# A change to a kernel

A Trainium2 kernel in raw Bass. Each change is traced through the code before it is run; then its result is given, and at the end why.

## The inputs

From the reference program:

~~~python
D_MODEL = 1024
BATCH = 1
SEQ = 256
DEPTH = 1
LRU_WIDTH = 1024
LRU_HEADS = 16
LRU_HEAD_DIM = LRU_WIDTH // LRU_HEADS
LRU_CONV = 4
LRU_C = 8.0
HYENA_WIDTH = 1024
HYENA_ORDER = 2
HYENA_CONV = 3
FILTER_EMB = 33
FILTER_BANDS = (FILTER_EMB - 1) // 2
FILTER_HIDDEN = 64
DECAY_FAST = 0.3
DECAY_SLOW = 1.5
DECAY_TARGET = 1e-2
N_BRANCHES = 2
IN_COLS = 2 * LRU_WIDTH + (HYENA_ORDER + 1) * HYENA_WIDTH + N_BRANCHES * D_MODEL
N_EXPERTS = 16
CAPACITY_FACTOR = 2
D_FF_EXPERT = 2 * D_MODEL
EPS = 1e-6
DEPTH_2 = 2
CHUNK = 64
N_MEM = 256
HEAD_DIM = 64
A_HEADS = 6
A_WIDTH = A_HEADS * HEAD_DIM
A_DECAY_LORA = 32
A_ICLR_LORA = 32
A_VRES_LORA = 32
A_GATE_LORA = 64
A_GN_EPS = 64e-5
A_PROJ = 3 * A_WIDTH + A_DECAY_LORA + A_ICLR_LORA + A_GATE_LORA
B_HEADS = 6
B_WIDTH = B_HEADS * HEAD_DIM
B_PREV_CHUNKS = 8
B_BAND = (B_PREV_CHUNKS + 1) * CHUNK
REL_MAX = 256
N_REL = CHUNK - 1 + REL_MAX + 1
C_GROUPS = 4
C_GROUP_DIM = 64
C_WIDTH = C_GROUPS * C_GROUP_DIM
X_HEADS = 4
def setup_inputs(seed=0):
    out = dict(first_inputs(seed))
    for name, value in second_inputs(seed + 1).items():
        if name != "x":
            out[name + "_2"] = value
    return out
def setup_inputs(seed=0):
    import zlib
    import numpy as np
    out = dict(_drawn_inputs(seed))
    spreads = {}
    factors = {'g_mix': 3.905,
     'lru_b_r': 8.0,
     'lru_b_i': 8.0,
     'conv_b_b': 8.0,
     'filt_b1': 5.806,
     'filt_b2': 2.816,
     'filt_freq': 8.0,
     'g_ffn': 3.399,
     'g_final': 4.459,
     'a_k_k_2': 8.0,
     'a_gn_b_2': 6.207,
     'b_q_gain_2': 5.756,
     'b_k_gain_2': 5.164,
     'norm_cross_2': 4.269,
     'norm_mem_2': 2.908,
     'x_q_gain_2': 4.378,
     'x_k_gain_2': 4.433}
    for name, (base, spread) in spreads.items():
        noise = np.random.default_rng([zlib.crc32(name.encode()), seed]).standard_normal(out[name].shape)
        drawn = base * np.exp(spread * noise) if base else spread * noise
        out[name] = __import__('jax').numpy.asarray(drawn.astype(out[name].dtype))
    for name, factor in factors.items():
        out[name] = (out[name] * factor).astype(out[name].dtype)
    return out
~~~

## The kernel

This version passes the check below. Parts that the changes do not touch are left out, as marked.

~~~python
import math
from contextlib import ExitStack
import numpy as np
import concourse.bass as bass
from concourse import mybir
F32 = mybir.dt.float32
F32R = mybir.dt.float32r
ALU = mybir.AluOpType
ACT = mybir.ActivationFunctionType
AXX = mybir.AxisListType.X
P = 128
T = 256
TT = T // P
D = 1024
KD = D // P
SLOT = 2048
RING = 4
ERING = 16
# ... lines 19 to 25 left out
AW = 384
HP = AW // P
# ... lines 28 to 35 left out
    cols, at = {}, 0
# ... lines 37 to 51 left out
    cols, at = {}, 0
# ... lines 53 to 96 left out
    tt = np.linspace(0.0, 1.0, T, dtype=f4)[:, None]
# ... lines 98 to 100 left out
    lo, hi = math.log(1e-2) / 1.5, math.log(1e-2) / 0.3
# ... lines 102 to 111 left out
    after = []
# ... lines 113 to 129 left out
        self.banks, self.sems, self.reader, self.count, self.at = banks, sems, [], [], {}
# ... lines 131 to 139 left out
    def was_read(self, eng, key):
        g = self.at[key]
        eng.wait_ge(self.sems[self.reader[g]], self.count[g])
    def claim(self, pe, key):
        g = self.at[key]
        assert g == self.next, (key, g, self.next)
        self.next += 1
        if g >= 4 and self.reader[g - 4]:
            pe.wait_ge(self.sems[self.reader[g - 4]], self.count[g - 4])
        return self.banks[g % 4]
# ... lines 150 to 172 left out
def small_plan():
    plan = []
    def add(reader, *key):
        plan.append((key, reader))
# ... lines 177 to 181 left out
        for kind in range(2):
# ... lines 183 to 200 left out
    for tt in range(TT):
# ... lines 202 to 205 left out
    for l in range(LAYERS):
        add("act", "norm", f"norm_ffn1{l}")
        if l == 0:
            add("act", "norm", "g_final")
# ... lines 210 to 217 stand in the diff
            for it in range(2):
                add("dve", "score", l, h, it)
        for h in range(6):
            add("act", "prob_tr", l, h)
# ... lines 222 to 236 stand in the diff
        turned(0, "abkv")
        for tt in range(TT):
            for x, r in (("A", "dve"), ("AT", "dve"), ("mean", "dve"), ("P2", "act"), ("P2T", "act"), ("BT", "dve"),
# ... lines 240 to 271 left out
def program(nc, A, out):
    ctx = ExitStack()
    with ctx:
# ... lines 275 to 281 left out
        def S(name):
            if name not in sems:
                sems[name] = ctx.enter_context(nc.semaphore(name))
            return sems[name]
        PCOL, npc = param_columns()
        CCOL, ncc = constant_columns()
        par = sb("par", [P, npc])
# ... lines 289 to 291 left out
        sq = sb("sq", [P, KD, T])
        rstd = sb("rstd", [P, T])
        tiny = sb("tiny", [P, 64])
        seam = sb("seam", [P, 64])
        v_first = sb("v_first", [P, HP, T])
# ... lines 297 to 302 left out
        scr, halves = shared("scr", SCR, [("halves", [P, 2 * KD * T])])
# ... lines 304 to 306 left out
        def at(kib, *shape, parts=P):
            n = math.prod(shape)
            v = scr[0:parts, int(kib * 256):int(kib * 256) + n]
            assert kib * 256 + n <= SCR
            names = " ".join("abcd"[:len(shape)])
            return v if len(shape) == 1 else v.rearrange(
                f"p ({names}) -> p {names}", **{k: s for k, s in zip("abcd", shape)})
        def pc(name, i=0, lo=0, hi=P):
            return par[lo:hi, PCOL[name] + i:PCOL[name] + i + 1]
        def cst(name, n):
            return con[:, CCOL[name]:CCOL[name] + n]
        ident, ones, bones = cst("ident", P), cst("ones", P), cst("bones", P)
        eps_col = con[:, CCOL["eps"]:CCOL["eps"] + 1]
        gneps_col = con[:, CCOL["gneps"]:CCOL["gneps"] + 1]
        plan, MOE, after = stream_plan()
# ... lines 322 to 339 left out
        XB = Banks(small_plan(), psx, x_read)
# ... lines 341 to 345 left out
        def x_ready(eng, *key):
            eng.wait_ge(x_done, XB.at[key] + 1)
            return XB.bank(key)
# ... lines 349 to 370 left out
        def m2(bank):
            return bank[:, :].rearrange("p (m t) -> p m t", m=2)
        def tri(bank, n=P):
            return bank[:, 0:HP * n].rearrange("p (q n) -> p q n", q=HP)
# ... lines 375 to 408 left out
        wr = v_first[:, 0, 0:KD * EXPERTS].rearrange("p (k e) -> p k e", k=KD)
        mem, mem_sq, rmem = at(40, KD, T), at(22, 2, 2, T), at(31, T)
        mem_n, kv_w = (x, sq), at(32, SLOT)
        kv_st, k_sq, k_rs, k_gain = at(26, 512), at(28, 2, T), at(30, T), at(15.75, LAYERS, 2)
        kv = nc.dram_tensor("kv", (LAYERS, 8, P, 512), F32, kind="Internal").ap()
        sg, fa = at(0, 2, 2, T), at(4, 2, 2, T)
# ... lines 415 to 439 stand in the diff
        xprob, xpT, xo = at(40, 8, T), at(48, 4, 2, T), at(56, 8, T)
        vdn, vup, vtmp = at(92.5, HP, 32), at(93, AW, parts=32), at(94.5, T, parts=32)
# ... lines 442 to 452 left out
        def _(pe):
            act_halves = (h_hi, h_lo)
            def done(ins):
                ins.then_inc(x_done, 1)
# ... lines 457 to 497 left out
            def dense(key, rhs=act_halves, g=None, ready=None, middle=None):
                b = m2(DB.claim(pe, key))
                w = cut(slot_of(key), k=KD)
                by_piece = g is not None or ready is not None
                tiles = [(m, k) for k in range(KD) for m in range(2)] if by_piece else [
                    (m, k) for m in range(2) for k in range(KD)]
                for m, k in tiles:
                    if g is not None and m == 0 and k % 2 == 0:
                        pe.wait_ge(h_ready, 4 * NORMS.index(g) + k // 2 + 1)
                    if ready and m == 0 and k % 2 == 0:
                        pe.wait_ge(S(ready[0]), ready[1] + k // 2 + 1)
                    if m == 0 and k == KD // 2:
                        rest_cut(slot_of(key))
                    if middle and (m, k) == (1, 0):
                        middle()
                    c = slice(m * P, (m + 1) * P)
                    first = (m, k) == (0, 0) if by_piece else k == 0
                    mm = three(b[:, m, :], [v[:, k, c] for v in w], [v[:, k, :] for v in rhs],
                               first, k == KD - 1, skip_group_check=by_piece)
                mm.then_inc(slots_done, 1)
# ... lines 518 to 778 left out
                    for e in range(2):
                        expert(pair, e, keys)
# ... lines 781 to 803 stand in the diff
                for k in range(KD):
                    c = slice(k * P, (k + 1) * P)
# ... lines 806 to 814 left out
                pe.wait_ge(S("qk_ready"), l + 1)
# ... lines 816 to 838 left out
                pe.wait_ge(S("pooled"), l + 1)
                pe.wait_ge(S(f"att_in{l}"), 32)
# ... lines 841 to 873 stand in the diff
                        src = {"a": al, "b": be, "k": kt, "v": ts[:, 6:9, :]}[x_]
                        if tt == 0 and x_ == "v":
                            pe.wait_ge(S("v_made"), l + 1)
                        elif tt == 0:
                            pe.wait_ge(S("rw_scaled"), 4 * l + "abk".index(x_) + 1)
# ... lines 879 to 918 left out
                def mix_out_part(i, ks, flag, first=False, last=False):
# ... lines 920 to 923 left out
                    pe.wait_ge(S(flag), l + 1)
# ... lines 925 to 932 left out
                for tt in range(TT):
# ... lines 934 to 970 left out
                    if tt == 0:
                        pe.wait_ge(S("rw_scaled"), 4 * l + 4)
# ... lines 973 to 1119 left out
        def _(act):
            def read(ins):
                ins.then_inc(x_read["act"], 1)
            def copy(o, i):
                return act.activation(o, i, ACT.Copy)
# ... lines 1125 to 1273 left out
            for i in range(4):
                x_made(act, "w_o", None, i)
                two = slice(2 * i, 2 * i + 2)
                act.activation(router_sq[:, two, :], x[:, two, :], ACT.Square).then_inc(sq_ready, 1)
# ... lines 1278 to 1287 left out
            for tt in range(TT):
                for i in range(2):
                    b = x_ready(act, "h_tok", tt, i)
                    read(act.activation(h_tok[:, tt, i * 512:(i + 1) * 512], b[:, :], ACT.Copy,
                                        scale=token_rs[:, tt:tt + 1]))
            act.wait_ge(S("mem_summed"), 1)
            act.activation(rmem, psd[1][:, 0:T], ACT.Sqrt, bias=eps_col, scale=1.0 / D).then_inc(S("mem_rooted"), 1)
# ... lines 1295 to 1297 left out
            def expert(pair, e, keys):
# ... lines 1299 to 1302 left out
                    copy(actT[:, :, :], psd[0][:, :].rearrange("p (b n) -> p b n", b=4)).then_inc(S("actT"), 1)
                    act.wait_ge(S("kv_made"), 2 * pair + e + 1)
                    if keys:
                        act.activation(k_sq, m2(psd[0]), ACT.Square).then_inc(S("k_squared"), 1)
                    act.wait_ge(S("kv_stage_free"), 32 * pair + 16 * e + 16)
                    copy(kv_st, psd[0][:, :]).then_inc(S("kv_read"), 1)
                    act.wait_ge(slots_done, PAIR * pair + first + ESLOTS)
                    copy(ye[:, 0, :], psd[2][:, :]).then_inc(S("ye_ready"), 1)
                    if keys:
                        act.wait_ge(S("k_summed"), 2 * pair + e + 1)
                        act.activation(k_rs, psd[1][:, 0:T], ACT.Sqrt, bias=eps_col,
                                       scale=1.0 / 256).then_inc(S("k_root"), 1)
# ... lines 1315 to 1325 left out
            def from_moe():
                q = 4 * NORMS.index("norm_ffn10")
                banks = [m2(XB.bank(("moe_acc", i))) for i in range(4)]
                for i in range(4):
# ... lines 1330 to 1332 left out
                    for m in range(2):
                        k = 2 * i + m
                        ins = act.activation(h_hi[:, k, :], banks[i][:, m, :], ACT.Copy, scale=seam_gain[:, k:k + 1])
                    ins.then_inc(S("act_hi_cut"), 1)
                prime(cutter, dense0)
                for i in range(4):
                    act.wait_ge(h_ready, q + i + 1)
                    for m in range(2):
                        k = 2 * i + m
                        ins = act.activation(late_sq[:, k, :], banks[i][:, m, :], ACT.Square,
                                             scale=seam_weight[:, k:k + 1])
                    ins.then_inc(sq_ready, 1)
                cut_ahead(cutter, dense0)
                for i in range(4):
                    XB.was_read(act, ("moe_acc", i))
                    two = slice(2 * i, 2 * i + 2)
                    act.activation(sq[:, two, :], x[:, two, :], ACT.Square).then_inc(S("final_sq"), 1)
                b = x_ready(act, "norm", "norm_ffn10")
                read(act.activation(rstd[:, :], b[:, 0:T], ACT.Sqrt, bias=seam_eps, scale=1.0 / D))
            for l in range(LAYERS):
# ... lines 1353 to 1357 left out
                    cutter.upto(slot_of(first))
                    late_norm(f"norm_ffn1{l}", "ffn2", l - 1, first)
                ffn("ffn1", l)
# ... lines 1361 to 1379 stand in the diff
                for hd in range(6):
                    act.wait_ge(S("score_max"), 6 * l + hd + 1)
                    for it, (lo_, hi_) in enumerate(((0, P), (P, AW))):
                        act.activation(prob[:, hd, lo_:hi_], prob[:, hd, lo_:hi_], ACT.Exp,
                                       bias=tiny[:, 2 * hd + it:2 * hd + it + 1],
                                       accum_out=tiny[:, 12 + 2 * hd + it:13 + 2 * hd + it])
                    act.drain().then_inc(S("score_exp"), 1)
                for hd in range(6):
                    b = x_ready(act, "prob_tr", l, hd)
                    read(copy(probT[:, hd, :, :], tri(b)))
                for q in range(HP):
                    b = x_ready(act, "att", l, q)
                    read(copy(ycat[:, 3 + q, :], b[:, 0:T]))
                b = m2(x_ready(act, "pool", l))
# ... lines 1394 to 1428 stand in the diff
                        read(copy(ab[:, :, 0:64], tri(b).rearrange("p q (h n) -> p (q h) n", h=2)))
                    elif x_ == "k":
                        read(copy(km[:, :, :], tri(b)))
                    else:
                        read(copy(v_tm[:, tt, :], b[:, 0:AW]))
# ... lines 1434 to 1436 left out
                def gn_square(tt):
                    act.wait_ge(S("y_mean"), 2 * l + tt + 1)
                    act.activation(yc2.rearrange("p (q t) -> p q t", q=HP), yy[:, :, tt * P:(tt + 1) * P],
                                   ACT.Square).then_inc(S("yc_sq"), 1)
                def gn_root(tt):
                    b = x_ready(act, "var", l, tt)
                    read(act.activation(tiny[:, 6 * tt:6 * tt + 6], b[:, 0:6], ACT.Sqrt, bias=gneps_col,
                                        scale=1.0 / 64))
                for x_ in "akv":
                    turned(0, x_)
                for tt in range(TT):
                    for name, dst in (("P2", "P2"), ("P2T", "P2T"), ("P4", "P4"), ("P4T", "P4T"), ("P8", "P2"),
# ... lines 1449 to 1460 left out
                        if tt == 0 and name == "P4T":
                            copy(h_hi[:, 3:8, :], ycat[:, 3:8, :]).then_inc(S("mix_rest_hi"), 1)
# ... lines 1463 to 1470 left out
                def mix_hi(tt):
                    tok = slice(tt * P, (tt + 1) * P)
                    act.wait_ge(S("mix_made"), 2 * l + tt + 1)
                    copy(h_hi[:, 0:3, tok], ycat[:, 0:3, tok]).then_inc(S("mix_hi"), 1)
# ... lines 1475 to 1480 left out
                for i in range(4):
                    cut_ahead(cutter, (("x_q", l), i))
                    DB.was_read(act, (("x_q", l), i))
                    act.activation(sqq[:, 2 * i:2 * i + 2, :], xq[:, 2 * i:2 * i + 2, :],
                                   ACT.Square).then_inc(S("x_sq"), 1)
# ... lines 1486 to 1502 left out
        def _(dve):
            def read(ins):
                ins.then_inc(x_read["dve"], 1)
            def dread(ins):
                ins.then_inc(d_read["dve"], 1)
            def tt_(o, a, b, op):
                return dve.tensor_tensor(o, a, b, op)
            def cut_weights(j, n, half):
# ... lines 1511 to 1513 left out
                tt_(w_lo[j % 2][:, c], ring[n % RING][:, c], w_hi[j % 2][:, c].bitcast(F32),
                    ALU.subtract).then_inc(lo_cut, 1)
# ... lines 1516 to 1521 left out
            def low(src, hi, lo, i, flag):
                two = slice(2 * i, 2 * i + 2)
                cut_act(src[:, two, :], hi[:, two, :], lo[:, two, :]).then_inc(S(flag), 1)
            def cut_acts(src, flag=None, pieces_=range(4)):
# ... lines 1526 to 1529 left out
                if flag:
                    dve.drain().then_inc(S(flag), 1)
# ... lines 1532 to 1793 left out
            for i in range(4):
# ... lines 1795 to 1798 left out
                for k in (2 * i, 2 * i + 1):
                    ins = dve.tensor_scalar(h[:, k, :], x[:, k, :], pc("g_ffn", k), None, ALU.mult)
                ins.then_inc(h_ready, 1)
# ... lines 1802 to 1839 left out
            dve.reciprocal(rmem, rmem).then_inc(S("mem_root"), 1)
# ... lines 1841 to 1877 left out
            def from_moe():
                q = 4 * NORMS.index("norm_ffn10")
                banks = [m2(XB.bank(("moe_acc", i))) for i in range(4)]
                for i in range(4):
                    pieces[0] += 1
                    dve.wait_ge(S("act_hi_cut"), pieces[0])
                    for m in range(2):
                        k = 2 * i + m
                        ins = dve.scalar_tensor_tensor(out=h_lo[:, k, :], in0=banks[i][:, m, :],
                                                       scalar=seam_gain[:, k:k + 1], in1=h_hi[:, k, :].bitcast(F32),
                                                       op0=ALU.mult, op1=ALU.subtract)
                    ins.then_inc(h_ready, 1)
# ... lines 1890 to 1895 left out
                dve.reciprocal(rstd[:, :], rstd[:, :])
                dve.drain()
            from_moe()
            for l in range(LAYERS):
                ffn("ffn1", l, f"norm_mix{l}", (("mix_in", l), 0))
                def project(i):
# ... lines 1902 to 1923 stand in the diff
                    dve.wait_ge(S("score_exp"), 6 * l + hd + 1)
                    dve.reciprocal(tiny[:, 40 + 2 * hd:42 + 2 * hd], tiny[:, 12 + 2 * hd:14 + 2 * hd])
                    dve.drain()
                    for it, (lo_, hi_) in enumerate(((0, P), (P, AW))):
                        j = 40 + 2 * hd + it
                        dve.tensor_scalar(prob[:, hd, lo_:hi_], prob[:, hd, lo_:hi_], tiny[:, j:j + 1], None, ALU.mult)
                    dve.drain().then_inc(S("prob"), 1)
                for hd in range(6):
# ... lines 1932 to 1938 left out
                    for it, (lo_, hi_) in enumerate(((0, P), (P, AW))):
                        dve.tensor_reduce(tiny[:, 24 + 2 * hd + it:25 + 2 * hd + it], prob[:, hd, lo_:hi_], AXX, ALU.max)
                    dve.drain()
                    dve.tensor_scalar(tiny[:, 2 * hd:2 * hd + 2], tiny[:, 24 + 2 * hd:26 + 2 * hd], -1.0, None, ALU.mult)
# ... lines 1943 to 1989 stand in the diff
                def masked(tt, name, n=64):
                    for p in range(2):
                        b = tri(x_ready(dve, name, l, tt, p), n)
                        for dst, mk in {"A": (("Aoff", "off32"), ("A", "low16")), "AT": (("AT", "up16"),),
                                        "BT": (("BT", "up32"),), "CT": (("CT", "upi32"),),
                                        "DT": (("DT", "upi32"),)}[name]:
                            ins = tt_(MATS[dst][p], b, mask(mk, n), ALU.mult)
# ... lines 1997 to 2007 left out
                def gn_centre(tt):
                    tok = slice(tt * P, (tt + 1) * P)
# ... lines 2010 to 2014 left out
                def gn_spread(tt):
# ... lines 2016 to 2019 left out
                    dve.tensor_copy(spread, sd.unsqueeze(2).broadcast_to([P, 6, 64])).then_inc(S("gn_spread"), 1)
                def gn_finish(tt):
                    tok = slice(tt * P, (tt + 1) * P)
# ... lines 2023 to 2025 left out
                    tt_(ycat[:, 0:3, tok], ycat[:, 0:3, tok], bonus_out[:, :, tok], ALU.add).then_inc(S("mix_made"), 1)
                def mix_lo(tt):
                    tok = slice(tt * P, (tt + 1) * P)
# ... lines 2029 to 2045 left out
                for tt in range(TT):
                    tok = slice(tt * P, (tt + 1) * P)
# ... lines 2048 to 2061 left out
                    if tt == 0:
                        for j in range(HP):
                            ins = dve.scalar_tensor_tensor(out=bonus_in[:, j, :], in0=r_[:, j, :],
                                                           scalar=pc(f"a_r_k{l}", j), in1=k_[:, j, :], op0=ALU.mult,
                                                           op1=ALU.mult)
                        ins.then_inc(S("rk_ready"), 1)
# ... lines 2068 to 2076 left out
                    else:
                        dve.wait_ge(S("mix_rest_hi"), l + 1)
                        tt_(h_lo[:, 3:8, :], ycat[:, 3:8, :], h_hi[:, 3:8, :].bitcast(F32),
                            ALU.subtract).then_inc(S("mix_rest"), 1)
# ... lines 2081 to 2144 left out
        def _(pool):
            def load(dst, src, flag):
                pool.dma_start(dst, src).then_inc(S(flag), 16)
# ... lines 2148 to 2197 left out
            for l in range(LAYERS):
# ... lines 2199 to 2203 left out
                load(poolw[:, :, :], A["pool_w"][l].rearrange("p (m n) -> p m n", m=2), f"att_in{l}")
                load(lora_up, A["lora_up"][l], f"lora_in{l}")
                if l:
# ... lines 2207 to 2212 stand in the diff
                pool.drain()
                src, start = up, 0
                for step, dst in ((1, wa), (2, wb), (4, wa), (8, wb)):
                    start += step
                    pool.tensor_tensor(dst[:, :, start:], src[:, :, start:], src[:, :, start - step:16 + T - step], ALU.add)
                    pool.drain()
                    tile, half = ((0, 0), (0, 1), (1, 0), (1, 1))[int(math.log2(step))]
                    r = slice(64 * half, 64 * half + 64)
                    inv_n = con[r, CCOL["invcnt"] + tile * T:CCOL["invcnt"] + (tile + 1) * T]
                    pool.tensor_tensor(sq[r, 6 + tile, :], dst[r, tile, 16:16 + T], inv_n, ALU.mult)
                    pool.drain()
                    src = dst
# ... lines 2225 to 2242 stand in the diff
                     f"kv_in{l}")
                for i in range(4):
                    load(xv[:, :, i * 256:(i + 1) * 256], kv[l, 4 + i].rearrange("p (t c) -> p t c", t=TT),
# ... lines 2246 to 2249 left out
        def _(sp):
# ... lines 2251 to 2256 left out
            sp.dma_start(par[:, :], A["params"]).then_inc(S("par_in"), 16)
            for n, (_, _, name, i) in enumerate(plan):
                slot(n, A[name][i])
            def expert_slot(s, pair):
                e8, t = 16 * pair + 8 * (s // ESLOTS), s % ESLOTS
                dst = e_ring[s % ERING]
# ... lines 2263 to 2265 left out
                else:
                    src = A["w_down"][bass.ds(e8 + t - 16, 1), :, :, :].rearrange("a i p c -> p (a i) c")
                    dst = dst.rearrange("p (i c) -> p i c", i=2)
                sp.dma_start(dst, src).then_inc(e_land[s % ERING], 16)
# ... lines 2270 to 2302 left out
            for m, (_, _, name, (l, i)) in enumerate(after):
# ... lines 2304 to 2309 left out
                dst = ring[n % RING][:, :]
                if name.endswith("_wo") and name.startswith("ffn"):
                    src = src.rearrange("i p c -> p i c")
                    dst = dst.rearrange("p (i c) -> p i c", i=2)
                elif name == "mix_in" and i == 10:
                    src, dst = src[:, 0:KD * P], dst[:, 0:KD * P]
                sp.dma_start(dst, src).then_inc(land[n % RING], 16)
# ... lines 2317 to 2319 left out
def kernel(**inputs):
# ... lines 2321 to 2332 left out
    PCOL, npc = param_columns()
# ... lines 2334 to 2347 left out
        for kind, name in enumerate(("lru_w_r", "lru_w_i")):
# ... lines 2349 to 2375 left out
    for which in ("ffn1", "ffn2"):
# ... lines 2377 to 2388 left out
~~~

## The check

Each version is built for the chip and then run in the instruction-level simulator with its race detector on. The run must end, and the outputs must be finite and agree with the reference within bounds. A version can fail by a data race, a semaphore race, a deadlock, NaN or inf, wrong values, a read of memory that it has not written, or a refusal by the build. The simulator fills memory that was never written with NaN and refuses most reads of bytes that still belong to an earlier tile.

## Change 1, to the kernel above

~~~diff
--- before.py
+++ after.py
@@ -210,8 +210,22 @@
         for i in range(4):
             add("dve", "ffn1", l, i)
         add("act", "norm", f"norm_mix{l}")
-        for i in range(3):
-            add("act", "qk_norm", l, i)
+        add("act", "kk_norm", l)
+        for i in range(2):
+            add("act", "lora", l, 0, i)
+        for tt in range(TT):
+            add("dve", "kk_tr", l, tt)
+        for kind in (1, 2):
+            for i in range(2):
+                add("act", "lora", l, kind, i)
+        add("act", "qk_norm", l)
+        if l:
+            add("act", "vdown", l)
+        for tt in range(TT):
+            add("dve", "k_tr", l, tt)
+        if l:
+            for i in range(2):
+                add("act", "vup", l, i)
         add("act", "av_tr", l, 0)
         add("act", "av_tr", l, 1)
         for h in range(6):
@@ -222,15 +236,6 @@
         for q in range(HP):
             add("act", "att", l, q)
         add("act", "pool", l)
-        for i in range(2):
-            add("act", "kk_norm", l, i)
-        for kind in range(3):
-            for i in range(2):
-                add("act", "lora", l, kind, i)
-        if l:
-            add("act", "vdown", l)
-            for i in range(2):
-                add("act", "vup", l, i)
         def turned(tt, names):
             for x in names:
                 add("dve" if x == "b" else "act", "rw_tr", l, tt, x)
@@ -415,25 +420,26 @@
         fa_hi, fa_lo = (halves[:, i * 1024:(i + 1) * 1024].rearrange("p (f i t) -> p f i t", f=2, i=2) for i in (2, 3))
         ycat, pb, ts = at(0, 8, T), at(8, NPB, T), at(29, 10, T)
         al, rt, be, kt = at(39, HP, T), at(42, HP, T), at(45, HP, T), at(48, HP, T)
-        rs3 = al
-        rq = tiny[:, 52:64]
+        rq, rkq, rkk = tiny[:, 52:64], tiny[:, 40:64], tiny[:, 12:24]
         v_tm, ab, bm, km = hx_at(8, TT, AW), at(85.5, 6, P), at(51, HP, P), at(57, HP, P)
         MATS = {n: [at(63 + 1.5 * (2 * i + p), HP, P) for p in range(2)] for i, n in enumerate(
             ("CT", "DT", "WU"))}
         MATS.update({n: [at(72 + 0.75 * (2 * i + p), HP, 64) for p in range(2)] for i, n in enumerate(
             ("A", "AT", "Aoff", "BT", "Q", "P2", "P2T", "P4", "P4T"))})
-        e1, e2, e3, kk, aa, gg, yy = (pb[:, 0:3, :], pb[:, 3:6, :], pb[:, 6:9, :], pb[:, 9:12, :],
-                                      pb[:, 12:15, :], pb[:, 15:18, :], pb[:, 18:21, :])
+        e1, e2, e3, yy = pb[:, 0:3, :], pb[:, 3:6, :], pb[:, 6:9, :], pb[:, 18:21, :]
+        kk, kk_squares, aa, v_gate = (at(72 + 3 * i, HP, T) for i in range(4))
+        kk_spread, k_spread = (at(84 + 3 * i, TT, 6, 64) for i in range(2))
+        gg = ycat[:, 0:3, :]
         MT, RT = hx_at(0, 4, HP, 64), at(88.5, HP, P)
         yc2, spread = sq[:, 0:2, :].rearrange("p a t -> p (a t)")[:, 0:AW], at(90, 6, 64)
         sqf = sq[:, :, :].rearrange("p a t -> p (a t)")
-        bonus_in, bonus_out = kk, aa
+        bonus_in, bonus_out = pb[:, 9:12, :], pb[:, 12:15, :]
         Xs = sqf[:, 704:704 + STATES * 192].rearrange("p (c q n) -> p c q n", c=STATES, q=HP)
         lora_up = at(91, AW)
         lo = ts[:, 9, :]
         rbias, prob = at(63, 6, 384), at(72, 6, 384)
         probT = at(81, 6, 3, P)
-        up, wa, wb = at(45, 2, 16 + T), at(48, 2, 16 + T), at(51, 2, 16 + T)
+        up, wa, wb = at(52.75, 2, 16 + T), at(54.875, 2, 16 + T), at(59, 2, 16 + T)
         poolw = at(90, 2, P)
         mn_hi, mn_lo = (halves[:, i * 2048:(i + 1) * 2048].rearrange("p (k t) -> p k t", k=KD) for i in (0, 1))
         xk, xv, xq = at(64, 8, T), at(80, TT, D), at(32, 8, T)
@@ -781,23 +787,67 @@
             pe.drain().then_inc(x_done, 4)
             for l in range(LAYERS):
                 ffn("ffn1", l)
-                for i in range(9):
+                def head_sums(b, col, squares):
+                    for q in range(HP):
+                        for it in range(TT):
+                            c = col + 4 * q + it
+                            mm = pe.matmul(b[:, c:c + 3:2], squares[:, q, it * P:(it + 1) * P], bones[:, 0:P:64],
+                                           start=True, stop=True)
+                    return mm
+                def roots_back(name, spread_):
+                    for tt in range(TT):
+                        b = tri(XB.claim(pe, (name, l, tt)))
+                        for q in range(HP):
+                            mm = pe.transpose(b[:, q, :],
+                                              spread_[:, tt, 2 * q:2 * q + 2, :].rearrange("p h n -> p (h n)"), ident)
+                        done(mm)
+                def lora(kind):
+                    r = (slice(0, 32), slice(32, 64), slice(64, 128))[kind]
+                    for i in range(2):
+                        b = m2(XB.claim(pe, ("lora", l, kind, i)))
+                        for m in range(2 if i == 0 else 1):
+                            c = (2 * i + m) * P
+                            mm = pe.matmul(b[:, m, :], lora_up[r, c:c + P], lo[r, :], start=True, stop=True)
+                        done(mm)
+                for i in range(10):
                     dense((("mix_in", l), i), g=f"norm_mix{l}" if i == 0 else None)
                     if i == 0:
                         norm(f"norm_mix{l}")
-                pe.wait_ge(S("qk_sq"), 3 * l + 3)
-                b = XB.claim(pe, ("qk_norm", l, 0))
-                for q in range(HP):
-                    for it in range(TT):
-                        mm = pe.matmul(b[:, 4 * q + it:4 * q + it + 3:2], sq[:, q, it * P:(it + 1) * P],
-                                       bones[:, 0:P:64], start=True, stop=True)
-                done(mm)
-                for i in range(2):
-                    b = m2(XB.claim(pe, ("qk_norm", l, 1 + i)))
-                    for m in range(2 - i):
-                        mm = pe.matmul(b[:, m, :], bones, sq[:, HP + 2 * i + m, :], start=True, stop=True)
-                    done(mm)
-                dense((("mix_in", l), 9))
+                    if i == 4:
+                        pe.wait_ge(S("kk_sq"), l + 1)
+                        done(head_sums(XB.claim(pe, ("kk_norm", l)), 0, kk_squares))
+                    if i == 6:
+                        pe.wait_ge(S(f"lora_in{l}"), 16 * (3 if l else 1))
+                        pe.wait_ge(S("lora_act"), 2 * l + 1)
+                        lora(0)
+                        pe.wait_ge(S("kk_spread"), l + 1)
+                        roots_back("kk_tr", kk_spread)
+                    if i == 7:
+                        lora(1)
+                        pe.wait_ge(S("lora_act"), 2 * l + 2)
+                        lora(2)
+                    if i == 8:
+                        pe.wait_ge(S("qk_sq"), 3 * l + 3)
+                        b = XB.claim(pe, ("qk_norm", l))
+                        head_sums(b, 12, sq[:, 0:HP, :])
+                        done(head_sums(b, 0, sq[:, HP:2 * HP, :]))
+                        if l:
+                            b = XB.claim(pe, ("vdown", l))
+                            for q in range(HP):
+                                mm = pe.matmul(b[0:32, 0:T], vdn[:, q, :], ts[:, 6 + q, :], start=(q == 0),
+                                               stop=(q == 2))
+                            done(mm)
+                    if i == 9:
+                        pe.wait_ge(S("k_spread"), l + 1)
+                        roots_back("k_tr", k_spread)
+                        if l:
+                            XB.was_read(pe, ("vdown", l))
+                            for j in range(2):
+                                b = m2(XB.claim(pe, ("vup", l, j)))
+                                for m in range(2 if j == 0 else 1):
+                                    c = (2 * j + m) * P
+                                    mm = pe.matmul(b[:, m, :], vup[:, c:c + P], vtmp, start=True, stop=True)
+                                done(mm)
                 key = (("mix_in", l), 10)
                 b, j = m2(DB.claim(pe, key)), dense_at[slot_of(key)]
                 pe.wait_ge(lo_cut, 2 * j + 2)
@@ -841,33 +891,6 @@
                 for m in range(2):
                     mm = pe.matmul(b[:, m, :], poolw[:, m, :], up[:, m, 16:16 + T], start=True, stop=True)
                 done(mm)
-                pe.wait_ge(S("kk_sq"), l + 1)
-                for i in range(2):
-                    b = m2(XB.claim(pe, ("kk_norm", l, i)))
-                    for m in range(2 if i == 0 else 1):
-                        mm = pe.matmul(b[:, m, :], bones, sq[:, 2 * i + m, :], start=True, stop=True)
-                    done(mm)
-                pe.wait_ge(S(f"lora_in{l}"), 16 * (3 if l else 1))
-                for kind, (r, n) in enumerate(((0, 32), (32, 32), (64, 64))):
-                    pe.wait_ge(S("lora_act"), 2 * l + 1 + (kind == 2))
-                    for i in range(2):
-                        b = m2(XB.claim(pe, ("lora", l, kind, i)))
-                        for m in range(2 if i == 0 else 1):
-                            c = (2 * i + m) * P
-                            mm = pe.matmul(b[:, m, :], lora_up[r:r + n, c:c + P], lo[r:r + n, :], start=True, stop=True)
-                        done(mm)
-                if l:
-                    b = XB.claim(pe, ("vdown", l))
-                    for q in range(HP):
-                        mm = pe.matmul(b[0:32, 0:T], vdn[:, q, :], ts[:, 6 + q, :], start=(q == 0), stop=(q == 2))
-                    done(mm)
-                    XB.was_read(pe, ("vdown", l))
-                    for i in range(2):
-                        b = m2(XB.claim(pe, ("vup", l, i)))
-                        for m in range(2 if i == 0 else 1):
-                            c = (2 * i + m) * P
-                            mm = pe.matmul(b[:, m, :], vup[:, c:c + P], vtmp, start=True, stop=True)
-                        done(mm)
                 rows = [slice(64 * p, 64 * p + 64) for p in range(2)]
                 def turned(tt, names):
                     for x_ in names:
@@ -1361,19 +1384,53 @@
                 first = (("mix_in", l), 0)
                 cutter.upto(slot_of(first))
                 late_norm(f"norm_mix{l}", "ffn1", l, first)
+                def lora(kind, dst, bias):
+                    for i in range(2):
+                        b = m2(x_ready(act, "lora", l, kind, i))
+                        for m in range(2 if i == 0 else 1):
+                            j = 2 * i + m
+                            ins = copy(dst[:, j, :], b[:, m, :]) if bias is None else act.activation(
+                                dst[:, j, :], b[:, m, :], ACT.Sigmoid, bias=pc(f"{bias}{l}", j))
+                        read(ins)
                 for i in range(11):
                     cut_ahead(cutter, (("mix_in", l), i))
                     if 5 <= i < 8:
                         DB.was_read(act, (("mix_in", l), i))
                         act.activation(sq[:, 2 * i - 10:2 * i - 8, :], pb[:, 2 * i:2 * i + 2, :],
                                        ACT.Square).then_inc(S("qk_sq"), 1)
+                    if i == 3:
+                        act.wait_ge(S("kk_raw"), l + 1)
+                        act.activation(kk_squares, kk, ACT.Square).then_inc(S("kk_sq"), 1)
+                    if i == 4:
+                        b = x_ready(act, "kk_norm", l)
+                        read(act.activation(rkk, b[:, 0:12], ACT.Sqrt))
+                    if i == 5:
+                        act.wait_ge(S("ts_made"), l + 1)
+                        act.activation(lo[0:32, :], lo[0:32, :], ACT.Tanh).then_inc(S("lora_act"), 1)
+                        act.activation(lo[64:128, :], lo[64:128, :], ACT.Sigmoid).then_inc(S("lora_act"), 1)
+                    if i == 6:
+                        lora(0, rt, "a_w0")
+                    if i == 7:
+                        lora(1, aa, "a_a0")
+                        lora(2, gg, None)
                     if i == 8:
-                        b = x_ready(act, "qk_norm", l, 0)
-                        read(act.activation(rq, b[:, 0:12], ACT.Sqrt, bias=eps_col, scale=1.0 / 64))
+                        b = x_ready(act, "qk_norm", l)
+                        read(act.activation(rkq, b[:, 0:24], ACT.Sqrt, bias=eps_col, scale=1.0 / 64))
+                        if l:
+                            b = x_ready(act, "vdown", l)
+                            read(copy(vtmp, b[0:32, 0:T]))
+                        act.wait_ge(S("decays"), l + 1)
+                        rate = math.exp(-0.5)
+                        act.activation(e3, be[:, :, :], ACT.Exp, scale=-rate).then_inc(S("decay_exp"), 1)
+                        act.activation(e2, kt[:, :, :], ACT.Exp, scale=rate).then_inc(S("decay_exp"), 1)
+                        act.activation(e1, kt[:, :, :], ACT.Exp, scale=-rate).then_inc(S("decay_exp"), 1)
+                    if i == 9 and l:
                         for n in range(2):
-                            b = m2(x_ready(act, "qk_norm", l, 1 + n))
-                            read(act.activation(rs3[:, 2 * n:2 + n, :], b[:, 0:2 - n, :], ACT.Sqrt, bias=eps_col,
-                                                scale=1.0 / 64))
+                            b = m2(x_ready(act, "vup", l, n))
+                            for m in range(2 if n == 0 else 1):
+                                j = 2 * n + m
+                                ins = act.activation(v_gate[:, j, :], b[:, m, :], ACT.Sigmoid, bias=pc("a_v0", j))
+                            read(ins)
                 for tt in range(TT):
                     b = x_ready(act, "av_tr", l, tt)
                     read(copy(v_tm[:, tt, :], b[:, 0:AW]))
@@ -1394,35 +1451,6 @@
                 for m in range(2):
                     ins = act.activation(ycat[:, 6 + m, :], b[:, m, :], ACT.Copy, scale=pc(f"c_pool_scale{l}", m))
                 read(ins)
-                act.wait_ge(S("kk_raw"), l + 1)
-                act.activation(sq[:, 0:3, :], kk, ACT.Square).then_inc(S("kk_sq"), 1)
-                act.activation(lo[0:32, :], lo[0:32, :], ACT.Tanh).then_inc(S("lora_act"), 1)
-                for i in range(2):
-                    b, m = m2(x_ready(act, "kk_norm", l, i)), 2 - i
-                    read(act.activation(al[:, 2 * i:2 * i + m, :], b[:, 0:m, :], ACT.Sqrt))
-                act.activation(lo[64:128, :], lo[64:128, :], ACT.Sigmoid).then_inc(S("lora_act"), 1)
-                for kind, (dst, bias) in enumerate(((rt, "a_w0"), (aa, "a_a0"), (gg, None))):
-                    for i in range(2):
-                        b = m2(x_ready(act, "lora", l, kind, i))
-                        for m in range(2 if i == 0 else 1):
-                            j = 2 * i + m
-                            ins = copy(dst[:, j, :], b[:, m, :]) if bias is None else act.activation(
-                                dst[:, j, :], b[:, m, :], ACT.Sigmoid, bias=pc(f"{bias}{l}", j))
-                        read(ins)
-                if l:
-                    b = x_ready(act, "vdown", l)
-                    read(copy(vtmp, b[0:32, 0:T]))
-                    for i in range(2):
-                        b = m2(x_ready(act, "vup", l, i))
-                        for m in range(2 if i == 0 else 1):
-                            j = 2 * i + m
-                            ins = act.activation(yy[:, j, :], b[:, m, :], ACT.Sigmoid, bias=pc("a_v0", j))
-                        read(ins)
-                act.wait_ge(S("decays"), l + 1)
-                rate = math.exp(-0.5)
-                act.activation(e3, be[:, :, :], ACT.Exp, scale=-rate).then_inc(S("decay_exp"), 1)
-                act.activation(e2, kt[:, :, :], ACT.Exp, scale=rate).then_inc(S("decay_exp"), 1)
-                act.activation(e1, kt[:, :, :], ACT.Exp, scale=-rate).then_inc(S("decay_exp"), 1)
                 def turned(tt, x_):
                     b = x_ready(act, "rw_tr", l, tt, x_)
                     if x_ == "a":
@@ -1902,22 +1930,73 @@
                     cut_ahead(cutter, (("mix_in", l), i))
                     b, m = m2(d_ready(dve, (("mix_in", l), i))), 2 if i < 10 else 1
                     dread(tt_(pb[:, 2 * i:2 * i + m, :], b[:, 0:m, :], by_token[:, 0:m, :], ALU.mult))
-                for i in range(9):
+                mu, gain = par[:, PCOL[f"a_mu{l}"]:PCOL[f"a_mu{l}"] + 10], tiny[:, 36:37]
+                r_, k_, v_ = ts[:, 0:3, :], ts[:, 3:6, :], ts[:, 6:9, :]
+                dve.tensor_scalar(tiny[:, 0:10], mu, -1.0, 1.0, ALU.mult, ALU.add)
+                tt_(gain, pc(f"b_q_gain{l}"), pc(f"b_k_gain{l}"), ALU.mult)
+                def shift(rows_):
+                    dve.drain()
+                    for j in rows_:
+                        dve.tensor_scalar(ts[:, j, :], pb[:, j, :], tiny[:, j:j + 1], None, ALU.mult)
+                    dve.drain()
+                    for j in rows_:
+                        dve.scalar_tensor_tensor(out=ts[:, j, 1:T], in0=pb[:, j, 0:T - 1], scalar=mu[:, j:j + 1],
+                                                 in1=ts[:, j, 1:T], op0=ALU.mult, op1=ALU.add)
+                    dve.drain()
+                def head_roots(roots, spread_, flag):
+                    for tt in range(TT):
+                        ins = dve.tensor_copy(spread_[:, tt, :, :],
+                                              roots[:, tt::2].unsqueeze(2).broadcast_to([P, 6, 64]))
+                    ins.then_inc(S(flag), 1)
+                for i in range(10):
                     project(i)
-                gain = tiny[:, 36:37]
-                tt_(gain, pc(f"b_q_gain{l}"), pc(f"b_k_gain{l}"), ALU.mult)
-                XB.was_read(dve, ("qk_norm", l, 0))
-                dve.reciprocal(rq, rq)
-                for n in range(2):
-                    XB.was_read(dve, ("qk_norm", l, 1 + n))
-                    dve.reciprocal(rs3[:, 2 * n:2 + n, :], rs3[:, 2 * n:2 + n, :])
-                dve.drain()
-                dve.tensor_scalar(rq, rq, 64 ** -0.5, None, ALU.mult)
-                for j in range(HP):
-                    dve.scalar_tensor_tensor(out=pb[:, 13 + j, :], in0=pb[:, 13 + j, :], scalar=gain,
-                                             in1=rs3[:, j, :], op0=ALU.mult, op1=ALU.mult)
-                dve.drain().then_inc(S("qk_ready"), 1)
-                project(9)
+                    if i < 5:
+                        shift((2 * i, 2 * i + 1))
+                    if i == 2:
+                        for j in range(HP):
+                            ins = dve.tensor_scalar(kk[:, j, :], k_[:, j, :], pc(f"a_k_k{l}", j), None, ALU.mult)
+                        ins.then_inc(S("kk_raw"), 1)
+                    if i == 4:
+                        dve.drain().then_inc(S("ts_made"), 1)
+                    if i == 5:
+                        XB.was_read(dve, ("kk_norm", l))
+                        dve.tensor_scalar(rkk, rkk, 1e-12, None, ALU.max)
+                        dve.drain()
+                        dve.reciprocal(rkk, rkk)
+                        dve.drain()
+                        head_roots(rkk, kk_spread, "kk_spread")
+                    if i == 6:
+                        for tt in range(TT):
+                            b, tok = tri(x_ready(dve, "kk_tr", l, tt)), slice(tt * P, (tt + 1) * P)
+                            read(tt_(kk[:, :, tok], b, kk[:, :, tok], ALU.mult))
+                    if i == 7:
+                        XB.was_read(dve, ("lora", l, 0, 1))
+                        for j in range(HP):
+                            dve.tensor_tensor_scan(kt[:, j, :], cst("reset", T), rt[:, j, :], 0.0, ALU.mult, ALU.add)
+                        dve.drain()
+                        tt_(be[:, :, :], kt[:, :, :], rt[:, :, :], ALU.subtract)
+                        dve.drain().then_inc(S("decays"), 1)
+                    if i == 8:
+                        XB.was_read(dve, ("qk_norm", l))
+                        dve.reciprocal(rkq, rkq)
+                        dve.drain()
+                        head_roots(rkq[:, 0:12], k_spread, "k_spread")
+                        dve.tensor_scalar(rq, rq, 64 ** -0.5, None, ALU.mult)
+                        XB.was_read(dve, ("lora", l, 1, 1))
+                        for j in range(HP):
+                            dve.tensor_scalar(rt[:, j, :], aa[:, j, :], -1.0, pc(f"a_k_a{l}", j), ALU.add, ALU.mult)
+                        dve.drain()
+                        dve.scalar_tensor_tensor(out=k_, in0=rt[:, :, :], scalar=1.0, in1=k_, op0=ALU.add, op1=ALU.mult)
+                        tt_(aa, kk, aa, ALU.mult)
+                    if i == 9:
+                        for tt in range(TT):
+                            b, tok = tri(x_ready(dve, "k_tr", l, tt)), slice(tt * P, (tt + 1) * P)
+                            read(dve.scalar_tensor_tensor(out=pb[:, 13:16, tok], in0=pb[:, 13:16, tok], scalar=gain,
+                                                          in1=b, op0=ALU.mult, op1=ALU.mult))
+                        dve.drain().then_inc(S("qk_ready"), 1)
+                        dve.wait_ge(S("decay_exp"), 3 * l + 1)
+                        dve.scalar_tensor_tensor(out=al[:, :, :], in0=kk, scalar=-1.0, in1=e3, op0=ALU.mult,
+                                                 op1=ALU.mult).then_inc(S("rw_scaled"), 1)
                 project(10)
                 dve.wait_ge(S(f"att_in{l}"), 32)
                 def normalise(hd):
@@ -1943,47 +2022,12 @@
                     dve.drain().then_inc(S("score_max"), 1)
                     if hd > 1:
                         normalise(hd - 2)
+                dve.wait_ge(S("decay_exp"), 3 * l + 3)
+                tt_(be[:, :, :], aa, e2, ALU.mult).then_inc(S("rw_scaled"), 1)
                 normalise(4)
+                tt_(kt[:, :, :], k_, e2, ALU.mult).then_inc(S("rw_scaled"), 1)
                 normalise(5)
-                mu = par[:, PCOL[f"a_mu{l}"]:PCOL[f"a_mu{l}"] + 10]
-                dve.tensor_scalar(tiny[:, 0:10], mu, -1.0, 1.0, ALU.mult, ALU.add)
-                dve.drain()
-                for j in range(10):
-                    dve.tensor_scalar(ts[:, j, :], pb[:, j, :], tiny[:, j:j + 1], None, ALU.mult)
-                dve.drain()
-                for j in range(10):
-                    dve.scalar_tensor_tensor(out=ts[:, j, 1:T], in0=pb[:, j, 0:T - 1], scalar=mu[:, j:j + 1],
-                                             in1=ts[:, j, 1:T], op0=ALU.mult, op1=ALU.add)
-                dve.drain()
-                r_, k_, v_ = ts[:, 0:3, :], ts[:, 3:6, :], ts[:, 6:9, :]
-                for j in range(HP):
-                    dve.tensor_scalar(kk[:, j, :], k_[:, j, :], pc(f"a_k_k{l}", j), None, ALU.mult)
-                dve.drain().then_inc(S("kk_raw"), 1)
-                XB.was_read(dve, ("kk_norm", l, 1))
-                dve.tensor_scalar(al[:, :, :], al[:, :, :], 1e-12, None, ALU.max)
-                dve.drain()
-                dve.reciprocal(al[:, :, :], al[:, :, :])
-                dve.drain()
-                tt_(kk, kk, al[:, :, :], ALU.mult)
-                XB.was_read(dve, ("lora", l, 0, 1))
-                for j in range(HP):
-                    dve.tensor_tensor_scan(kt[:, j, :], cst("reset", T), rt[:, j, :], 0.0, ALU.mult, ALU.add)
-                dve.drain()
-                tt_(be[:, :, :], kt[:, :, :], rt[:, :, :], ALU.subtract)
-                dve.drain().then_inc(S("decays"), 1)
-                XB.was_read(dve, ("lora", l, 2, 1))
-                for j in range(HP):
-                    dve.tensor_scalar(rt[:, j, :], aa[:, j, :], -1.0, pc(f"a_k_a{l}", j), ALU.add, ALU.mult)
-                dve.drain()
-                dve.scalar_tensor_tensor(out=k_, in0=rt[:, :, :], scalar=1.0, in1=k_, op0=ALU.add, op1=ALU.mult)
-                tt_(aa, kk, aa, ALU.mult)
-                dve.wait_ge(S("decay_exp"), 3 * l + 1)
-                dve.scalar_tensor_tensor(out=al[:, :, :], in0=kk, scalar=-1.0, in1=e3, op0=ALU.mult,
-                                         op1=ALU.mult).then_inc(S("rw_scaled"), 1)
-                dve.drain()
-                dve.wait_ge(S("decay_exp"), 3 * l + 3)
-                for dst, a_, b_ in ((be, aa, e2), (kt, k_, e2), (rt, r_, e1)):
-                    tt_(dst[:, :, :], a_, b_, ALU.mult).then_inc(S("rw_scaled"), 1)
+                tt_(rt[:, :, :], r_, e1, ALU.mult).then_inc(S("rw_scaled"), 1)
                 rows = [slice(64 * p, 64 * p + 64) for p in range(2)]
                 def mask(name, n=64):
                     return cst(name, n).unsqueeze(1).broadcast_to([P, HP, n])
@@ -2207,6 +2251,18 @@
                     load(vdn[:, :, :], A["a_v_down"].rearrange("(q p) n -> p q n", p=P), f"lora_in{l}")
                     load(vup, A["a_v_up"], f"lora_in{l}")
                 sum_squares(f"norm_mix{l}")
+                v_, vf = ts[:, 6:9, :], v_first[:, :, :]
+                pool.wait_ge(S("ts_made"), l + 1)
+                if l:
+                    pool.tensor_tensor(vf, vf, v_, ALU.subtract)
+                    pool.drain()
+                    XB.was_read(pool, ("vup", l, 1))
+                    pool.tensor_tensor(vf, vf, v_gate, ALU.mult)
+                    pool.drain()
+                    pool.tensor_tensor(v_, v_, vf, ALU.add)
+                else:
+                    pool.tensor_copy(vf, v_)
+                pool.drain().then_inc(S("v_made"), 1)
                 DB.was_read(pool, (("mix_in", l), 10))
                 pool.memset(up[:, :, 0:16], 0.0)
                 pool.tensor_copy(up[:, :, 16:16 + T], pb[:, 19:21, :])
@@ -2225,18 +2281,6 @@
                 pool.drain()
                 pool.tensor_tensor(up[:, :, 16:16 + T], sq[:, 6:8, :], up[:, :, 16:16 + T], ALU.subtract)
                 pool.drain().then_inc(S("pooled"), 1)
-                v_, vf = ts[:, 6:9, :], v_first[:, :, :]
-                pool.wait_ge(S("kk_raw"), l + 1)
-                if l:
-                    XB.was_read(pool, ("vup", l, 1))
-                    pool.tensor_tensor(vf, vf, v_, ALU.subtract)
-                    pool.drain()
-                    pool.tensor_tensor(vf, vf, yy, ALU.mult)
-                    pool.drain()
-                    pool.tensor_tensor(v_, v_, vf, ALU.add)
-                else:
-                    pool.tensor_copy(vf, v_)
-                pool.drain().then_inc(S("v_made"), 1)
                 pool.wait_ge(S("state_sum"), STATES * (l + 1))
                 pool.wait_ge(S("kv_stage_free"), 16 + 16 * EXPERTS)
                 load(xk[:, :, :].rearrange("p (i m) t -> p i (m t)", m=2), kv[l, 0:4].rearrange("i p c -> p i c"),
~~~

### Trace

1. The diff, hunk by hunk.
 - `small_plan`: new PSUM order `kk_norm`, `lora 0` x2, `kk_tr` x2, `lora 1`/`lora 2` x2 each, `qk_norm`, `vdown`, `k_tr` x2, `vup` x2, then `av_tr`. The later group is removed.
 - Views: `rkq`, `rkk` in `tiny`; `kk`, `kk_squares`, `aa`, `v_gate` at 72+3i; `kk_spread`, `k_spread` at 84 and 87; `gg` in `ycat`; `up`, `wa`, `wb` moved.
 - PE: the small matmuls move between the `mix_in` slots; the old block after `pool` goes.
 - ACT: squares, roots, tanh, sigmoids and decay exponentials move into the `mix_in` loop.
 - DVE: shift, `kk`, decays, `k_` and `aa` move into the loop; the `be` product goes after the score heads, `kt` and `rt` between and after `normalise(4)` and `normalise(5)`.
 - Pool: `v_made` work moves ahead of the pooling and waits on `ts_made`.

2. Does the bank claim order agree with the plan? Relative numbers: kk_norm 0, lora0 1-2, kk_tr 3-4, lora1 5-6, lora2 7-8, qk_norm 9. PE claims 0 at i=4, 1 to 4 at i=6, 5 to 8 at i=7, 9 and (l=1) `vdown` at i=8, then `k_tr` and `vup` at i=9. The `assert g == self.next` holds for these.

3. Can those claims deadlock? Claim 7 waits for the read of 3, `kk_tr` 0, which DVE reads at its i=6 after `project(6)`. PE has already issued dense 6 by then. Claim 5 needs lora0's first read, by ACT at i=6. PE at i=6 waits for `kk_spread`, which DVE raises at i=5 after ACT's `kk_norm` root at i=4. PE at i=8 waits for `qk_sq` 3l+3, raised by ACT at i=5, 6 and 7. ACT at i=8 waits for `decays` from DVE i=7, and DVE at i=8 then waits for ACT's `qk_norm` read. Every edge points backward in slot number, so no cycle appears.

4. Do the root columns fit? `head_sums(b, 12, ...)` writes c = 12+4q+it with step 2: 12 to 23; column 0 gives 0 to 11. ACT reads `b[:, 0:24]` into `tiny[:, 40:64]`. `rkk` uses 12 to 23, and `accum_out` writes the same columns only after the scores, behind `qk_ready`. The shift factors hold 0 to 9 and `gain` 36. `normalise` writes 40 to 51, the k roots, already copied into `k_spread`; q roots stay at 52 to 63. This closes by the columns.

5. Do the pooling buffers still collide with `al`, `rt`, `be`, `kt` (39 to 51)? `up` takes 2*272*4 = 2176 bytes, 2.125 KiB: 52.75 to 54.875; `wa` 54.875 to 57; `wb` 59 to 61.125. `bm` is 51 to 52.5 and `km` 57 to 58.5. They are disjoint.

6. Are e1, e2, e3 free when ACT writes them? They are `pb` rows 0 to 8. ACT waits for `decays` l+1, raised by DVE at i=7 after all shifts (i<5), each of which drained. Rows 13 to 15, the attention keys, are no longer shared with `aa`. That closes too.

7. What shares bytes with the new region at 72? Sizes: HP*T*4 = 3072 bytes, 3 KiB. So `kk` is 72-75, `kk_squares` 75-78, `aa` 78-81, `v_gate` 81-84, `kk_spread` 84-87, `k_spread` 87-90. Against them, `prob = at(72, 6, 384)`: 9216 bytes, 72-81, 1.5 KiB a head. Head 0 is 72-73.5, head 3 is 76.5-78, head 4 is 78-79.5, head 5 is 79.5-81. `probT` is 81-90. Heads 4 and 5 cover exactly `aa`.

8. Is `kk` dead before head 0? Its last readers on DVE are `tt_(aa, kk, aa, ALU.mult)` at i=8 and the `al` product at i=9, both ahead of `project(10)` and the heads. `kk` closes.

9. Is `aa` dead before heads 4 and 5? It is written at i=8 on DVE. Its next reader is `tt_(be[:, :, :], aa, e2, ALU.mult)`, placed after the whole `for hd in range(6)` loop. In that loop, the DVE lines `dve.tensor_reduce(..., prob[:, hd, lo_:hi_], AXX, ALU.max)` reduce the scores of heads 4 and 5 from 78-81. The few lines before the reduce are left out, but "score" banks have reader "dve" and the reduce needs the scores in `prob`, so they have replaced `aa` by then.

10. Is ACT's access to the same bytes ordered with that read? ACT does, per head, `act.wait_ge(S("score_max"), 6 * l + hd + 1)` and then an in-place `ACT.Exp` on `prob[:, hd, ...]`. For l=0, head 4 starts once `score_max` is 5, and head 5 once it is 6. DVE at hd=5 raises 6 and runs `normalise(3)`, which waits for `score_exp` 4; this covers heads 0 to 3. Next it waits for `decay_exp` 3, raised by ACT at i=8, long before. Then it reads `aa`, bytes 78-81. The waits for `score_exp` 5 and 6 stand in `normalise(4)` and `normalise(5)`, both after the read. ACT's write of head 5 starts on the same `score_max` 6 that DVE has just passed. Nothing orders the ACT write and the DVE read. The Trainium skill's architecture page says engines run in parallel and synchronise only through semaphores.

11. Did the old layout avoid this? There `aa` was `pb[:, 12:15, :]` and the products came after `normalise(5)`, so `prob` never met it. The move to 78 with the late `be` product is what creates the overlap.

12. Remaining places. `v_gate` (81-84) is read by pool after `vup` in layer 1, and ACT writes `probT` head 0 there; pool's `v_made` is awaited in PE's later `turned` work, so that order is not visible either, though time separates the two widely. `kk_spread` and `k_spread` are read by PE before its `prob_tr` transposes, in PE program order, and `done` of those precedes ACT's write. The `kt` and `rt` products read `k_`, `r_`, e2 and e1, outside `prob`.

13. Weighing: the values in `be` would be wrong as well, since `aa` holds scores or exponentials. But the unordered pair of step 10 exists on every schedule in layer 0, and the race detector meets it at that instruction, before any output is compared. The forecast is a data race on 78-81 KiB between ACT's in-place Exp and DVE's read of `aa`, with wrong values behind it.

Verdict before the run: it fails with a data race (chance of passing: 4 in 100).

### Result

The version failed with a data race.

~~~text
RaceCondition: Single-core race (core 0)
READ(scr) without proper synchronization with prior op WRITE(scr) which is Activation instruction #497, but this READ is only synchronized with Activation instructions through #493.
Prior Instruction I-15707 : ACT Activation out=[dt.float32@scr_set+20480:[[24576, 128], [1, 256]], dt.float32@tiny_set+23:[[64, 128], [1, 1]]] in=[dt.float32@scr_set+20480:[[24576, 128], [1, 256]], dt.float32@tiny_set+11:[[64, 128], [1, 1]], 1, 0] func=ActivationFunctionType.Exp 
Current Instruction I-18554 : DVE TensorTensor wait:S[decay_exp]>=3 out=[dt.float32@scr_set+11520:[[24576, 128], [1, 768]]] in=[dt.float32@scr_set+19968:[[24576, 128], [1, 768]], dt.float32@scr_set+2816:[[24576, 128], [1, 768]]] op=AluOpType.mult  update:S[rw_scaled]++1
~~~

## Trying a fix

Step 10 found it: the prior write is head 5's second Exp (20480, sum at `tiny` 23); the current read is `aa` at 19968 for `be`. The product must precede the score writes. Step 12's unordered `v_gate` read against the `probT` copies gets a wait too.

~~~diff
--- before.py
+++ after.py
@@ -1442,4 +1442,6 @@
                                        accum_out=tiny[:, 12 + 2 * hd + it:13 + 2 * hd + it])
                     act.drain().then_inc(S("score_exp"), 1)
+                if l:
+                    act.wait_ge(S("v_made"), l + 1)
                 for hd in range(6):
                     b = x_ready(act, "prob_tr", l, hd)
@@ -1998,4 +2000,6 @@
                         dve.scalar_tensor_tensor(out=al[:, :, :], in0=kk, scalar=-1.0, in1=e3, op0=ALU.mult,
                                                  op1=ALU.mult).then_inc(S("rw_scaled"), 1)
+                        dve.wait_ge(S("decay_exp"), 3 * l + 2)
+                        tt_(be[:, :, :], aa, e2, ALU.mult).then_inc(S("rw_scaled"), 1)
                 project(10)
                 dve.wait_ge(S(f"att_in{l}"), 32)
@@ -2024,5 +2028,4 @@
                         normalise(hd - 2)
                 dve.wait_ge(S("decay_exp"), 3 * l + 3)
-                tt_(be[:, :, :], aa, e2, ALU.mult).then_inc(S("rw_scaled"), 1)
                 normalise(4)
                 tt_(kt[:, :, :], k_, e2, ALU.mult).then_inc(S("rw_scaled"), 1)
~~~

`aa` is now consumed at i=9, before any score reaches 78 KiB, and `be` at 45 to 48 KiB is free once `e3` has been computed. `rw_scaled` keeps its order and count. The `v_made` wait depends only on work that ACT finished at i=9, so no cycle appears. The remaining risk is a hidden clash of the moved views, such as `gg` in `ycat`, with left-out lines. Chance of passing: 77 in 100.

The patched version passed the check.

The run confirms that the patched lines pass; the version was not run on a chip. The `be` move cures the fault: `aa` is read before the scores arrive. It gives up that product's late place among the last heads. No run tested the `v_made` wait alone, so it is not proven. The forecast's "depends only on work that ACT finished at i=9" is false: Pool also waits on DVE's `ts_made`, raised at i=4, still without a cycle.

## Why change 1 failed

The deciding rule is in the message and in the Trainium skill's architecture overview: engines are ordered only by semaphores, and unsynchronised access to the same memory is a real hazard. Before the change, `aa` and the vup gate lay in `pb`, rows 12 to 14 and 18 to 20, away from `prob` and `probT`. A wait for the last Exp at the old place would only have silenced the race report on `aa`, since the bytes would likely already hold scores. A chip would likely get a wrong `be` (not run).

The trace in hindsight. The forecast was right, and step 10 decided it on the layout of step 7. One sentence of step 3 is false: not every edge points backward in slot number. DVE at i=8 waits for ACT's `qk_norm` read at i=8, and ACT at i=4 waits for PE's `kk_norm` at i=4. In each such pair the awaited work does not itself wait for the waiting engine's work at or after that wait, so these edges close no cycle, and the verdict did not rest on them. Step 12 also names only `probT` head 0 over `v_gate`; at 1.5 KiB a head, heads 0 and 1 cover it.

Step 9 rested on left-out lines for how scores enter `prob`. Step 12's "time separates the two widely" was a guess and orders nothing. The second place it named is likely real from the printed code: in layer 1 Pool reads `v_gate` and ACT writes `probT` over it, with no printed order before that write. The patched version does not have it, because ACT waits for `v_made` first. The failing run settles the `aa` doubt only; its message says nothing about `v_gate` or about the wrong values of step 13.

To carry over. When a change moves a buffer onto another view's bytes, or delays a reader of a buffer that shares bytes, compute both byte ranges. Then check that the last read comes before the first write of the overlapping view: in program order, with a drain or a wait that covers the read between the two, where one engine does both, and across engines through semaphore waits that lead from the completed read to the write.
